# A change to a kernel

A Trainium2 kernel in raw Bass. Each change is traced through the code before it is run; then its result is given, and at the end why.

## The inputs

From the reference program:

~~~python
D_MODEL = 1024
BATCH = 1
SEQ = 512
DEPTH = 2
N_A_LAYERS = DEPTH // 2
N_B_LAYERS = DEPTH - N_A_LAYERS
D_FF = 4 * D_MODEL
NORM_EPS = 1e-6
NEG = -1e30
DIFF_HEAD_DIM = 64
DIFF_HEADS = D_MODEL // (2 * DIFF_HEAD_DIM)
Q_BLOCK = 128
REL_BUCKETS = 32
REL_MAX_DIST = 128
REL_HEADS = 2 * DIFF_HEADS
NSA_HEAD_DIM = 64
NSA_HEADS = D_MODEL // NSA_HEAD_DIM
NSA_KV_HEADS = 4
NSA_GROUP = NSA_HEADS // NSA_KV_HEADS
CMP_LEN = 32
CMP_STRIDE = 16
CMP_HIDDEN = 256
SLC_LEN = 64
SLC_TOPK = 16
SLC_FORCED_LOCAL = 2
FORCE_BONUS = 1e4
WINDOW = 512
NSA_Q_BLOCK = 32
NSA_IN_COLS = NSA_HEADS * NSA_HEAD_DIM + 3 * NSA_HEADS
KV_COLS = 6 * NSA_KV_HEADS * NSA_HEAD_DIM
DEPTH_2 = 1
D_MIX = D_MODEL
SSD_WIDTH = D_MIX // 2
SSD_HEAD_DIM = 64
SSD_HEADS = SSD_WIDTH // SSD_HEAD_DIM
SSD_GROUPS = 2
SSD_STATE = 128
SSD_CONV = 4
SSD_CHUNK = 128
ATTN_WIDTH = D_MIX // 4
ATTN_HEAD_DIM = 64
ATTN_HEADS = ATTN_WIDTH // ATTN_HEAD_DIM
ATTN_BLOCK = 128
CONV_KERNEL = 31
N_EXPERT_GROUPS = 4
def setup_inputs(seed=0):
    out = dict(first_inputs(seed))
    for name, value in second_inputs(seed + 1).items():
        if name != "x":
            out[name + "_2"] = value
    return out
def setup_inputs(seed=0):
    import zlib
    import numpy as np
    out = dict(_drawn_inputs(seed))
    spreads = {}
    factors = {'attn_norm': 4.241,
     'a_subln': 5.806,
     'kv_ada_b': 6.801,
     'kv_norm': 8.0,
     'cmp_pos': 4.323,
     'norm_mix_g_2': 5.763,
     'ssd_conv_b_2': 6.833,
     'ssd_d_2': 64.0,
     'ssd_norm_g_2': 8.0,
     'fox_f_bias_2': 48.872,
     'fox_norm_g_2': 8.0,
     'cm_conv_b_2': 8.0,
     'cm_ln_g_2': 8.0,
     'cm_ln_b_2': 8.0,
     'norm_ffn_g_2': 5.463,
     'b_router_group_2': 8.0,
     'b_router_expert_2': 8.0,
     'final_norm_g_2': 8.287}
    for name, (base, spread) in spreads.items():
        noise = np.random.default_rng([zlib.crc32(name.encode()), seed]).standard_normal(out[name].shape)
        drawn = base * np.exp(spread * noise) if base else spread * noise
        out[name] = __import__('jax').numpy.asarray(drawn.astype(out[name].dtype))
    for name, factor in factors.items():
        out[name] = (out[name] * factor).astype(out[name].dtype)
    return out
~~~

## The kernel

This version passes the check below. Parts that the changes do not touch are left out, as marked.

~~~python
import math
from contextlib import ExitStack
import numpy as np
import concourse.bass as bass
from concourse import mybir
F32 = mybir.dt.float32
I32 = mybir.dt.int32
U32 = mybir.dt.uint32
ACT = mybir.ActivationFunctionType
ALU = mybir.AluOpType
AX = mybir.AxisListType
P = 128
T = 512
NT = T // P
D = 1024
KT = D // P
CH = 4096
RING = 4
EPS = 1e-6
NEG = -1e30
HD = 64
SCALE = HD ** -0.5
DIFF_HEADS = 8
LAM_INIT = 0.8 - 0.6 * math.exp(0.0)
BUCKETS, MAX_DIST = 32, 128
NSA_G, NSA_R = 4, 4
N_CMP = 31
# ... lines 28 to 35 stand in the diff
PINNED = 2
ABSENT = 4096
ADA_A0 = 2
DIFF = 2 * DIFF_HEADS + 2
STREAM = {}
def stream_plan():
    at = 0
    for name, n in (("ada_a", ADA_A0), ("diff", DIFF), ("out_a", 2), ("mlp1_a", 16), ("mlp2_a", 16),
                    ("cmp", 3), ("nsa", 4 * NSA_G), ("out_b", 2), ("mlp1_b", 16), ("mlp2_b", 16),
                    ("mix", 6), ("out_m", 2)):
        STREAM[name] = (at, n)
        at += n
    return at
N_STREAM = stream_plan()
VEC = {}
def vec_plan():
    at = 0
    for name, n in (("c", 8), ("c2", 8), ("ada_b0", 48), ("ada_b1", 64), ("ada_b2", 48),
                    ("attn_norm0", 8), ("attn_norm1", 8), ("mlp_norm0", 8), ("mlp_norm1", 8),
                    ("kv_norm", 8), ("final_norm", 8), ("norm_mix", 8), ("norm_ffn", 8),
                    ("subln", 1), ("ssd_conv_w", 32), ("ssd_conv_b", 8),
                    ("ssd_norm_g", 4), ("ssd_d", 4), ("cm_conv_w", 62), ("cm_conv_b", 2),
                    ("cm_ln_g", 2), ("cm_ln_b", 2), ("fox_norm_g", 2), ("cmp_pos", 32),
                    ("dt_bias", 8), ("a_log", 8), ("f_bias", 4), ("b_rg", 4), ("b_re", 32),
                    ("lam", 256), ("w_gates", 8 * 48), ("w_route", 8 * 36),
                    ("cmp_w2k", 256), ("cmp_w2v", 128), ("rel_bias", 16)):
        VEC[name] = (at, n)
        at += n
    return at
N_VEC = vec_plan()
CON = {}
def con_plan():
    at = 0
    for name, n in (("ident", 128), ("tri_ones", 512), ("neg_upper_t", 128), ("neg_future", 128),
                    ("bucket", 512), ("cmp_neg", 128), ("cmp_ok", 128), ("tri_strict", 128),
                    ("prio4", 4), ("prio32", 32), ("lt32", 32), ("blk", OVER), ("tie", 32), ("tie_rows", 1), ("row", 1), ("iota", 128), ("flip", 128),
                    ("edge", BLOCKS + OVER + 1), ("token", 8), ("choice", 8)):
# ... lines 73 to 87 left out
class Phase:
# ... lines 89 to 92 left out
    def sem(self, name):
        s = self.stack.enter_context(self.nc.semaphore(name))
        self.sems.append(s)
# ... lines 96 to 101 left out
def fl(m, name, rows=P):
    at, n = VEC[name]
    return m.vec[0:rows, at:at + n]
# ... lines 105 to 109 left out
def load_stream(m, sp, n0, n1):
    first, count = STREAM["nsa"]
    for a, z, source, shift, width in ((0, first, m.stream, 0, CH), (first, first + count, m.d_nsa, first, 1024),
                                       (first + count, N_STREAM, m.stream, count, CH)):
        load_range(m, sp, max(n0, a), min(n1, z), source, shift, width)
def load_range(m, sp, n0, n1, source, shift, width):
    while n0 < n1:
        rounds = (n1 - n0) // RING
        if n0 >= RING and rounds >= 2:
            with sp.Fori(0, rounds) as i:
                for s in range(RING):
                    n = n0 + s
                    sp.wait_ge(m.free[n % RING], n // RING + i)
                    sp.dma_start(m.ring[:, n % RING, 0:width],
                                 source[bass.ds(n - shift + i * RING, 1), :, :].rearrange("o p n -> p (o n)")
                                 ).then_inc(m.full[n % RING], 16)
            n0 += rounds * RING
        else:
            if n0 >= RING:
                sp.wait_ge(m.free[n0 % RING], n0 // RING)
            sp.dma_start(m.ring[:, n0 % RING, 0:width], source[n0 - shift]).then_inc(m.full[n0 % RING], 16)
# ... lines 131 to 134 left out
def condition_rows(m):
    return m.big[:, 13568:13568 + D]
def modulation_tile(m, dve, n, j, row, out):
    w = m.ring[:, n % RING, j * D:(j + 1) * D]
    return dve.scalar_tensor_tensor(w, w, 1.0, row, ALU.mult, ALU.mult, accum_out=out)
# ... lines 140 to 146 left out
def phase_start(nc, m):
    at, n = STREAM["ada_a"]
    with Phase(nc) as ph:
# ... lines 150 to 157 left out
        with nc.Block(no_gpsimd_drain=True) as block:
            @block.sync
            def _(sp):
                sp.dma_start(m.vec[:], m.d_vec).then_inc(small, 16)
# ... lines 162 to 166 left out
            def _(act):
                act.wait_ge(small, 16)
                act.activation(sg, m.vec[:, 0:16], ACT.Exp, scale=-1.0).then_inc(sig, 1)
# ... lines 170 to 179 left out
                act.activation(m.st[:, 0:NT], m.ps[:, 3:3 + NT, 0], ACT.Sqrt, bias=m.eps[:, 0:1], scale=1.0 / D
# ... lines 181 to 186 left out
            def _(dve):
# ... lines 188 to 197 left out
                dve.tensor_tensor(m.cact[:], m.vec[:, 0:16], sg, ALU.mult).then_inc(sig, 1)
# ... lines 199 to 212 left out
                for c in range(n):
# ... lines 214 to 219 left out
                    dve.sem_inc(m.free[(at + c) % RING], 1)
# ... lines 221 to 244 left out
def inverse_rms_rows(m, pe_done, n, dve, c1, st, sums, width, asked, rooted):
# ... lines 246 to 249 left out
    dve.tensor_scalar(st, sums, 1.0 / width, EPS, ALU.mult, ALU.add).then_inc(asked, 1)
# ... lines 251 to 277 left out
def sum_squares(m, pe, out, parts):
    for i in range(NT):
        for j, (sq, factor) in enumerate(parts):
# ... lines 281 to 289 left out
    for _ in range(n):
        pe.matmul(m.ps[:, bank, 0:P], con(m, "ident"), con(m, "ident"), start=True, stop=True)
def scale_rows(m, dve, outs, scaled, tiles=range(KT)):
    for j, (_, out) in enumerate(outs):
# ... lines 294 to 296 left out
def shift_rows(act, outs, scaled, h_ok):
    for j, (shift, out) in enumerate(outs):
# ... lines 299 to 306 left out
def diff_order():
    order = [("head", 0), ("mod", 2), ("mod", 3), ("head", 1)]
    for h in range(1, DIFF_HEADS - 1):
        order += [("mod", c) for c in sorted(MOD_HEAD) if MOD_HEAD[c] == h] + [("head", h + 1)]
    return order
DIFF_ORDER = diff_order()
def phase_diff(nc, m):
    at, _ = STREAM["diff"]
# ... lines 315 to 330 left out
    width = [512, 384, 384]
# ... lines 332 to 335 left out
    place = lambda h, i, mm: 8 * h + 2 * rows.index(i) + mm
    heads = DIFF_HEADS
    with Phase(nc) as ph:
# ... lines 339 to 345 left out
        def weights(h):
            return at + DIFF_ORDER.index(("head", h))
        def taken(h):
            return [c for c in range(4, 12) if MOD_HEAD[c] == h]
        with nc.Block(no_gpsimd_drain=True) as block:
# ... lines 351 to 364 left out
            def _(pe):
# ... lines 366 to 418 left out
                def finish(h):
                    pe.wait_ge(comb, 4 * h + 4)
                    for c, kts in enumerate(turned):
# ... lines 422 to 469 left out
            def _(act):
# ... lines 471 to 500 left out
                for h in range(heads):
# ... lines 502 to 512 left out
                    for c in (0, 2):
# ... lines 514 to 516 left out
                        act.activation(aT[:, koff[c]:koff[c] + width[c]], m.ps[:, landing[c], 0:width[c]], ACT.Copy
# ... lines 518 to 524 left out
            def _(dve):
                c1 = Chain(dve, chn)
                def k_evac(h):
                    dve.wait_ge(proj, 3 * h + 3)
                    dve.sem_inc(m.free[weights(h) % RING], 1)
# ... lines 530 to 541 left out
                def first_rows(c):
                    n = at + DIFF_ORDER.index(("mod", c))
# ... lines 544 to 548 left out
                    dve.sem_inc(m.free[n % RING], 1)
                    c1.link(first_gains(m, dve, c1, 2 * c, 2 * c + 2))
                    scale_rows(m, dve, outs, hs, (2 * c, 2 * c + 1))
                def modulate(c, j):
                    n = at + DIFF_ORDER.index(("mod", c))
# ... lines 554 to 557 left out
                    if j == 3:
                        dve.wait_ge(mod_done, 4 * (c - 1))
                        dve.sem_inc(m.free[n % RING], 1)
# ... lines 561 to 565 left out
                for h in range(heads):
# ... lines 567 to 589 left out
                    dve.tensor_copy(aT[:, koff[1]:koff[1] + width[1]], m.ps[:, landing[1], 0:width[1]]).then_inc(tr_d, 1)
# ... lines 591 to 596 left out
def phase_residual(nc, m, name, actT, gate, gains, parts=(), silu=()):
# ... lines 598 to 600 left out
    pairs = [(c, q) for c in range(2) for q in range(2)]
# ... lines 602 to 605 left out
    p1_all = m.tmp[:, 0:4 * H]
    u2, u3, u4 = (m.tmp[:, 4 * H + H * j:5 * H + H * j] for j in range(3))
    results = [m.tmp[:, 7 * H:8 * H], m.rs[:, 0:H], m.rs[:, H:2 * H]]
    b11, b12, b21, b22 = actT[:, 0:4, 0:H], actT[:, 0:4, H:T], actT[:, 4:8, 0:H], actT[:, 4:8, H:T]
    def quarters(p):
        c, q = pairs[p]
# ... lines 612 to 616 left out
    def out_of(name, p):
        if name in ("P1", "P2"):
            return m.ps[:, 2 * (p // 2) + (name == "P2"), H * (p % 2):H * (p % 2) + H]
        return m.ps[:, 4 + (5 * p + late.index(name)) % 4, 0:H]
    def order_of(name, p):
        return {"P1": p + 1, "P2": p + 5}[name] if name in ("P1", "P2") else 8 + 5 * p + late.index(name) + 1
    with Phase(nc) as ph:
# ... lines 624 to 630 left out
        with nc.Block(no_gpsimd_drain=True) as block:
# ... lines 632 to 638 left out
            def _(pe):
# ... lines 640 to 642 left out
                def ready(k):
                    if parts:
                        pe.wait_ge(normed, k + 1)
                    if k in silu:
                        pe.wait_ge(active, silu.index(k) + 1)
# ... lines 648 to 660 left out
                for p, (c, q) in enumerate(pairs):
# ... lines 662 to 668 left out
                for p in range(4):
# ... lines 670 to 680 left out
                    if p == 2:
                        pe.wait_ge(prod, order_of("P3", 1))
                        pe.sem_inc(m.free[at % RING], 1)
# ... lines 684 to 696 left out
                pe.sem_inc(m.free[(at + 1) % RING], 1)
# ... lines 698 to 709 left out
            def _(act):
                for j, k in enumerate(silu):
# ... lines 712 to 717 left out
                for j in range(8):
                    c, q = pairs[j // 2]
# ... lines 720 to 725 left out
                act.activation(m.st[:, 0:NT], m.ps[:, 0, 0:NT], ACT.Sqrt, bias=m.eps[:, 0:1], scale=1.0 / D).then_inc(rooted, 1)
            @block.vector
            def _(dve):
# ... lines 729 to 734 left out
                def sums(p):
                    c, q = pairs[p]
# ... lines 737 to 757 left out
                for j, (gain, scale) in enumerate(gains):
# ... lines 759 to 773 left out
                for p, (c, q) in enumerate(pairs):
# ... lines 775 to 800 left out
def phase_mlp(nc, m, name1, name2, shift, gate, cvec, mod_out, mod_bias, width, gains, inner=None):
    hid = m.big[:, :].rearrange("p (f t) -> p f t", f=32)
    tiles = width // P
    crow = m.tmp[:, 0:D]
# ... lines 805 to 809 left out
    def modulation(dve, n, j0, j1, o, done, total):
# ... lines 811 to 813 left out
        for j in range(j0, min(j1, tiles)):
            w = m.ring[:, slot, j * D:(j + 1) * D]
            dve.scalar_tensor_tensor(w, w, 1.0, crow, ALU.mult, ALU.mult, accum_out=mod_out[:, o + j:o + j + 1]).then_inc(done, 1)
        if j1 == 4:
            dve.wait_ge(done, total)
            dve.sem_inc(m.free[slot], 1)
# ... lines 820 to 823 left out
    p1, u2, u3, u4 = (m.tmp[:, 1024 + H * j:1024 + H * (j + 1)] for j in range(4))
    bank = dict(P1=0, P6=1, P5=2, P7=3, P2=4, P4=5, P3=6)
    b11, b12, b21, b22 = m.hT[:, 0:4, 0:H], m.hT[:, 0:4, H:T], m.hT[:, 4:8, 0:H], m.hT[:, 4:8, H:T]
    pairs = [(c, q) for c in range(8) for q in range(2)]
    def position(i, name):
        if i < 2 and name in ("P1", "P2"):
            return 2 * i + int(name[1])
        if i < 2:
            return 4 + 5 * i + ("P6", "P5", "P7", "P4", "P3").index(name) + 1
        return PRODUCTS * i + ("P1", "P6", "P5", "P7", "P2", "P4", "P3").index(name) + 1
# ... lines 834 to 850 left out
    factors = m.tmp[:, 1024:1040].rearrange("p (f c) -> p f c", c=2)
    either = m.tmp[:, 1040:1044].rearrange("p (f c) -> p f c", c=2)
# ... lines 853 to 864 left out
    with Phase(nc) as ph:
# ... lines 866 to 880 left out
        with nc.Block(no_gpsimd_drain=True) as block:
# ... lines 882 to 895 left out
            def _(pe):
# ... lines 897 to 907 left out
                for i in range(2):
                    a11, a12, a21, a22 = quarters(*pairs[i])
# ... lines 910 to 913 left out
                for i, (c, q) in enumerate(pairs):
# ... lines 915 to 920 left out
                    if i and q == 0:
                        pe.wait_ge(prod, PRODUCTS * i)
                        pe.sem_inc(m.free[chunk1(c - 1)[0]], 1)
# ... lines 924 to 949 left out
                pe.wait_ge(prod, PRODUCTS * len(pairs))
                pe.sem_inc(m.free[chunk1(7)[0]], 1)
# ... lines 952 to 956 left out
                def products(s, names):
# ... lines 958 to 963 left out
                    for name in names:
# ... lines 965 to 970 left out
                        if first and not half:
                            for taken in dict(P1=[p1_ok], P6=[u2_ok], P5=[u4_ok, c22], P7=[u3_ok], P2=[c11], P4=[c21],
                                              P3=[c12])[name]:
                                pe.wait_ge(taken, len(pairs))
# ... lines 975 to 983 left out
                def released(chunk):
                    pe.wait_ge(prod2, PRODUCTS * 4 * (chunk + 1))
                    pe.sem_inc(m.free[chunk2(chunk // 4, chunk % 4)[0]], 1)
# ... lines 987 to 1024 left out
            def _(act):
# ... lines 1026 to 1033 left out
                for i, (c, q) in enumerate(pairs):
# ... lines 1035 to 1059 left out
                if inner is None:
                    act.wait_ge(summed, 4)
                    act.activation(m.st[:, 0:NT], sums_at[:, 0, :], ACT.Sqrt, bias=m.eps[:, 0:1], scale=1.0 / D).then_inc(rooted, 1)
                else:
                    act.wait_ge(whole, 1)
                    act.activation(m.st[:, 0:NT], m.st[:, 0:NT], ACT.Sqrt, bias=m.eps2[:], scale=1.0 / D).then_inc(rooted, 1)
                    act.activation(m.st[:, NT:2 * NT], m.st[:, NT:2 * NT], ACT.Sqrt, bias=m.eps[:, 0:1], scale=1.0 / D
                                   ).then_inc(rooted, 1)
            @block.vector
            def _(dve):
# ... lines 1070 to 1088 left out
                sums_a(*pairs[0])
# ... lines 1090 to 1092 left out
                sums_b(*pairs[0], 0)
                dve.wait_ge(cond_ok, 1)
                for i, (c, q) in enumerate(pairs):
# ... lines 1096 to 1107 left out
                    if i + 1 < len(pairs):
                        sums_a(*pairs[i + 1])
# ... lines 1110 to 1117 left out
                    if i + 1 < len(pairs):
                        sums_b(*pairs[i + 1], i + 1)
                        ada(c, 2 * q + 1, 2 * q + 2)
                c2 = Chain(dve, chn2)
                def sums(s):
# ... lines 1123 to 1129 left out
                    if s == 0:
                        dve.wait_ge(prod, PRODUCTS * len(pairs))
# ... lines 1132 to 1192 left out
                if inner is not None:
                    dve.wait_ge(c11, len(pairs))
# ... lines 1195 to 1201 left out
                for s, (half, c, k) in enumerate(steps):
# ... lines 1203 to 1214 left out
                for j, (gain, scale) in enumerate(gains):
# ... lines 1216 to 1230 left out
def phase_cmp(nc, m):
    at, _ = STREAM["cmp"]
# ... lines 1233 to 1238 left out
    with Phase(nc) as ph:
# ... lines 1240 to 1250 left out
        with nc.Block(no_gpsimd_drain=True) as block:
# ... lines 1252 to 1260 left out
            def _(pe):
# ... lines 1262 to 1279 left out
                pe.sem_inc(m.free[at % RING], 1)
                pe.wait_ge(split, 16)
                for s in range(2):
# ... lines 1283 to 1292 left out
                    pe.sem_inc(m.free[(at + 1 + s) % RING], 1)
                pe.wait_ge(act1, 1)
                pe.matmul(m.ps[:, 7, 0:192], con(m, "flip"), m.tmp[:, 0:192], start=True, stop=True).then_inc(gl, 1)
# ... lines 1296 to 1308 left out
            def _(act):
# ... lines 1310 to 1312 left out
                act.activation(m.tmp[:, 0:192], m.ps[:, 4, 0:192], ACT.Sigmoid).then_inc(act1, 1)
# ... lines 1314 to 1340 left out
def phase_nsa(nc, m):
    at, _ = STREAM["nsa"]
# ... lines 1343 to 1354 left out
    t = m.tmp
# ... lines 1356 to 1363 left out
    width = [512, 384, 384]
# ... lines 1365 to 1368 left out
    place = lambda n, i, h: 8 * n + 2 * rows.index(i) + h
# ... lines 1370 to 1373 left out
    with Phase(nc) as ph:
# ... lines 1375 to 1382 left out
        with nc.Block(no_gpsimd_drain=True) as block:
# ... lines 1384 to 1401 left out
            def _(pe):
# ... lines 1403 to 1458 left out
                def transposes(n):
# ... lines 1460 to 1465 left out
                    for c, kts in enumerate(turned):
# ... lines 1467 to 1529 left out
            def _(act):
                def evac(g, v):
                    j = pieces[v]
                    act.wait_ge(proj, 4 * g + v + 1)
                    act.sem_inc(m.free[(at + j) % RING], 1)
# ... lines 1535 to 1557 left out
                for n in range(units):
# ... lines 1559 to 1569 left out
                    for c in range(3):
# ... lines 1571 to 1573 left out
                        act.activation(aT[:, 0, koff[c]:koff[c] + width[c]], m.ps[:, landing(c, 0), 0:width[c]],
# ... lines 1575 to 1585 left out
            def _(dve):
# ... lines 1587 to 1640 left out
                for n in range(units):
# ... lines 1642 to 1654 left out
                    for c in range(3):
# ... lines 1656 to 1658 left out
                        dve.tensor_copy(aT[:, 1, koff[c]:koff[c] + width[c]], m.ps[:, landing(c, 1), 0:width[c]]).then_inc(tr_d, 1)
MIX = {}
def mix_plan():
# ... lines 1662 to 1666 left out
    MIX["free"] = (at, 16384 - at)
# ... lines 1668 to 1672 left out
def phase_mix(nc, m):
    at, _ = STREAM["mix"]
# ... lines 1675 to 1683 left out
    sg = m.tmp[:, 0:1024].rearrange("p (j t) -> p j t", j=2)
    hn = lambda a: a.rearrange("p (r l) -> p r l", r=4)
    r0, f0 = MIX["raw"][0], MIX["free"][0]
# ... lines 1687 to 1689 left out
    btok = m.tmp[:, 0:256].rearrange("p (s n) -> p s n", s=2)
    er = m.tmp[:, 512:1536].rearrange("p (s n) -> p s n", s=2)
    prev = m.tmp[:, 1536:2048].rearrange("p (g n) -> p g n", g=2)
# ... lines 1693 to 1698 left out
    sqa = [m.tmp[:, 512 * j:512 * j + 512] for j in range(3)]
    sqb = m.tmp[:, 1536:2048]
# ... lines 1701 to 1715 left out
    width = [512, 384, 384]
    rows = (3, 2, 1, 0)
    turned = ((0,), (1,), (2, 3))
    place = lambda n, i, h: 8 * n + 2 * rows.index(i) + h
# ... lines 1720 to 1724 left out
    with Phase(nc) as ph:
# ... lines 1726 to 1740 left out
        with nc.Block(no_gpsimd_drain=True) as block:
# ... lines 1742 to 1749 left out
            def _(pe):
                def piece(n, k0, k1):
# ... lines 1752 to 1772 left out
                    if k1 == KT:
                        last.then_inc(tile_in, 1)
                        if j == 3:
                            pe.wait_ge(tile_in, n + 1)
                            pe.sem_inc(m.free[(at + c) % RING], 1)
# ... lines 1778 to 1842 left out
                def transposes(n):
                    pe.wait_ge(scaled, 8 * n + 8)
                    for c, kts in enumerate(turned):
# ... lines 1846 to 1884 left out
                pe.sem_inc(m.free[at % RING], 1)
# ... lines 1886 to 1948 left out
            def _(act):
# ... lines 1950 to 1987 left out
                def copies(n):
                    for c in range(3):
# ... lines 1990 to 1992 left out
                        act.activation(aT[0][:, koff[c]:koff[c] + width[c]], m.ps[:, landing(c, 0), 0:width[c]],
# ... lines 1994 to 2063 left out
            def _(dve):
# ... lines 2065 to 2139 left out
                def copies(n):
                    for c in range(3):
# ... lines 2142 to 2144 left out
                        dve.tensor_copy(aT[1][:, koff[c]:koff[c] + width[c]], m.ps[:, landing(c, 1), 0:width[c]]).then_inc(tr_d, 1)
# ... lines 2146 to 2215 left out
                        dve.wait_ge(yd, n + 1)
                        if c == 0:
                            dve.wait_ge(expd, 4)
                            dve.tensor_copy(prev[:, g, :], m.ps[:, 7, 0:256]).then_inc(stn, 1)
                        else:
                            hp = prev[:, g, :].rearrange("p (r d) -> p r d", r=4)
                            c1.link(dve.tensor_tensor(hp, hp, cd[:, c, 4 * g:4 * g + 4, None].to_broadcast([P, 4, HD]), ALU.mult))
                            dve.tensor_tensor(prev[:, g, :], prev[:, g, :], m.ps[:, 7, 0:256], ALU.add).then_inc(stn, 1)
                    else:
                        dve.wait_ge(yd, n + 1)
                        for j in range(2):
                            dve.scalar_tensor_tensor(m.oT[:, 2 * g + j, :], xbc[:, 2 * g + j, :], fl(m, "ssd_d")[:, 2 * g + j:2 * g + j + 1],
                                                     m.ps[:, 2 + j, :], ALU.mult, ALU.add).then_inc(fin, 1)
                dve.wait_ge(fin, 4)
                z_gate(0)
                bias(0, rows)
                dve.wait_ge(mean_in, 1)
                dve.tensor_scalar(mean, m.ps[:, 1, :], 1.0 / 256, None, ALU.mult).then_inc(cent, 1)
                dve.wait_ge(cent, 1)
                for j in range(2):
                    dve.tensor_tensor(m.oT[:, 6 + j, :], cv[:, j, :], mean, ALU.subtract).then_inc(cent, 1)
                bias(1, rows[0:2])
                z_gate(1)
                scale(0)
                bias(1, rows[2:4])
                copies(0)
                z_gate(2)
                scale(1)
                add_pair(0)
                add_pair(1)
                z_gate(3)
                copies(1)
                add_pair(2)
                dve.wait_ge(rooted, 1)
# ... lines 2250 to 2258 stand in the diff
            stages += [("g", t + 1), ("u", t + 1)]
        elif t + 1 == BLOCKS:
            stages += [("g", t), ("u", t)]
# ... lines 2262 to 2271 stand in the diff
def load_expert(m, sp, i):
    kind, t, rank = LOADS[i]
    e = rank
# ... lines 2275 to 2282 stand in the diff
    rows = m.big[:, 8192:12288].rearrange("p (i n) -> p i n", i=NT)
    s = m.tmp
    at = [0]
    def take(n):
        at[0] += n
        return s[:, at[0] - n:at[0]]
    cmp = take(OVER * EXPERTS).rearrange("p (b e) -> p b e", b=OVER)
    bex = take(OVER)
    incl = take(EXPERTS)
    lg3 = take(NT * 36).rearrange("p (i n) -> p i n", i=NT)
    gl, el = lg3[:, :, 0:EGROUPS], lg3[:, :, EGROUPS:36]
    gq = take(NT * EGROUPS).rearrange("p (i n) -> p i n", i=NT)
    ge = take(NT * EGROUPS).rearrange("p (i n) -> p i n", i=NT)
    hot = [take(NT * EXPERTS).rearrange("p (i n) -> p i n", i=NT) for _ in range(2)]
    both = take(NT * EXPERTS).rearrange("p (i n) -> p i n", i=NT)
    sl = take(NT * EXPERTS).rearrange("p (i n) -> p i n", i=NT)
    sl2 = take(NT * EXPERTS).rearrange("p (i n) -> p i n", i=NT)
    sc = take(NT * 8).rearrange("p (j i) -> p j i", j=8)
    cnt, over, start, tmp32, key, rank, base, cap, jump, less, more, at_rank = (take(EXPERTS) for _ in range(12))
    key_rows, rank_rows = take(1), take(1)
    ahead = take(NT * EXPERTS).rearrange("p (i n) -> p i n", i=NT)
    first = take(NT)
    nbc = take(2)
    assert at[0] <= 2048
    pick = m.big[:, 13312:13824].rearrange("p (i n) -> p i n", i=NT)
    PL = BLOCKS + OVER
    row_of = m.big[:, 12288:13312].rearrange("p (n r) -> p n r", n=2 * NT)
    step = m.big[:, 13824:13824 + 8 * (PL + 1)].rearrange("p (n b) -> p n b", n=2 * NT)
    in_block = m.big[:, 14080:14080 + 8 * PL].rearrange("p (n b) -> p n b", n=2 * NT)
    table = m.big[:, 15360:15360 + 24 * PL].rearrange("p (n v b) -> p n v b", n=2 * NT, v=3)
    block_of = take(2 * NT)
    xt0 = expert_rows(m)[:, 0, :]
    bufs = weight_buffers(m)
    ident = con(m, "ident")
    bc = lambda a, n: a[:, :, None].to_broadcast([P, NT, n])
    ibc = lambda a, n: a[:, None, :].to_broadcast([P, NT, n])
    with Phase(nc) as ph:
# ... lines 2320 to 2327 left out
        with nc.Block(no_gpsimd_drain=True) as block:
            @block.tensor
            def _(pe):
# ... lines 2331 to 2375 left out
                for j in range(2):
                    pe.wait_ge(m.wfull[j], 16)
                    for k in range(KT):
# ... lines 2379 to 2386 left out
                        pe.matmul(m.ps[:, 2 + j, :], xt0[:, k * P:(k + 1) * P], bufs[j][:, k * 512:(k + 1) * 512],
# ... lines 2388 to 2407 left out
            def _(dve):
# ... lines 2409 to 2413 left out
                bias = m.vec[:, VEC["b_rg"][0]:VEC["b_rg"][0] + 36]
# ... lines 2415 to 2453 left out
                c1.link(dve.scalar_tensor_tensor(key, cnt, float(EXPERTS), con(m, "tie"), ALU.mult, ALU.add))
# ... lines 2455 to 2457 left out
                dve.tensor_scalar(less[0:EXPERTS, :], key[0:EXPERTS, :], key_rows[0:EXPERTS, 0:1], None, ALU.is_lt).then_inc(compared, 1)
                c1.link(dve.tensor_scalar(more[0:EXPERTS, :], key[0:EXPERTS, :], key_rows[0:EXPERTS, 0:1], None, ALU.is_gt))
# ... lines 2460 to 2470 left out
                c1.link(dve.tensor_scalar(cap, rank, float(FULL), -float(P // 2), ALU.is_ge, ALU.mult))
# ... lines 2472 to 2480 left out
                c1.link(dve.tensor_scalar(base, rank, float(P // 2), float(FULL * P // 2), ALU.mult, ALU.add))
# ... lines 2482 to 2488 left out
                c1.link(dve.tensor_scalar(start, start, float(P), float(BLOCKS * P), ALU.mult, ALU.add))
# ... lines 2490 to 2503 left out
                for n, a in enumerate((con(m, "token"), con(m, "choice"), m.wts[:].rearrange("p j i -> p (j i)"))):
# ... lines 2505 to 2516 left out
                c1.link(dve.tensor_tensor(cmp, con(m, "blk")[:, :, None].to_broadcast([P, OVER, EXPERTS]),
                                          incl[:, None, :].to_broadcast([P, OVER, EXPERTS]), ALU.is_ge))
                c1.link(dve.tensor_reduce(bex, cmp, AX.X, ALU.add))
                c1.link(dve.tensor_scalar(bex, bex, float(EXPERTS - 1), None, ALU.min))
                c1.link(dve.tensor_copy(m.bexp[:, 0:OVER], bex))
                c1.link(dve.tensor_copy(m.bexp[:, OVER:OVER + 1], incl[:, EXPERTS - 1:EXPERTS]))
            @block.sync
            def _(sp):
                for i in range(HELD_EARLY, WBUF):
                    if LOADS[i][2] >= PINNED:
                        sp.wait_ge(ordered, 1)
                    if i == 7:
                        sp.wait_ge(tr, NT)
                    elif i == 8:
                        sp.wait_ge(xpick, 2)
                        sp.wait_ge(m.written, 16 * NT)
                    load_expert(m, sp, i)
            @block.gpsimd
            def _(pool):
                pool.wait_ge(m.written, 16 * NT)
                pool.wait_ge(xpick, 2)
                pool.wait_ge(slotted, 1)
                for t in (1, 2):
                    gather_rows(m, pool, gathered_rows(m)[t % 2], PLACES[t]).then_inc(m.xin[t % 2], 16)
def phase_experts(nc, m):
    b = m.big
    bufs = weight_buffers(m)
    two = lambda o, n: b[:, o:o + 2 * n].rearrange("p (s n) -> p s n", s=2)
    xb = gathered_rows(m)
    xt = expert_rows(m)
    hid = [m.vec[:, D:D + 512], m.rs[:]]
    unused = CON["tri_ones"][0] + D
    ht = [m.zero[:], m.con[:, unused:unused + 512]]
    y = two(12288, 1024)
# ... lines 2551 to 2557 stand in the diff
            "xtr", "xa", "xd", "g_ok", "u_ok", "sil", "hid_ok", "htr", "ht_ok", "dn", "ya", "yb"))
        turned, kept, spread_ok, loose, placed, joined = (sem(x) for x in (
            "turned", "kept", "spread_ok", "loose", "placed", "joined"))
        yo = [sem(f"yo{j}") for j in range(2)]
        yin = [sem(f"yin{j}") for j in range(NT)]
        tail = FinalNorm(m, sem)
        def weights(kind, t):
            return [i for i, x in enumerate(LOADS) if x[:2] == (kind, t)]
        with nc.Block(no_gpsimd_drain=True) as block:
            @block.sync
# ... lines 2568 to 2574 stand in the diff
                sp.wait_ge(xtr, last)
                sp.dma_start(final_gain(m), m.d_final).then_inc(m.gain_in, 16)
                sp.wait_ge(dn, last)
                for s in range(2):
                    sp.wait_ge(yo[s], 16 * ((last + 1 - s) // 2))
                for i in range(NT):
                    for j in range(2):
                        sp.dma_start(yrows[j][:, i, :], m.d_yt[j * T + i * P:j * T + (i + 1) * P, :]).then_inc(yin[i], 16)
                tail.store(sp, 0)
            @block.gpsimd
            def _(pool):
                pool.wait_ge(m.zfill, 32)
                for t in range(BLOCKS):
                    if 3 <= t + 2 < BLOCKS:
                        pool.wait_ge(xtr, t + 1)
                        gather_rows(m, pool, xb[t % 2], PLACES[t + 2]).then_inc(m.xin[t % 2], 16)
                    if t < last:
                        pool.wait_ge(ya, t + 1)
                        pool.wait_ge(yb, t + 1)
                        col = BLOCKS + OVER + PLACES[t]
                        pool.indirect_dma_start(m.d_yt, bass.IndirectOffsetOnAxis(ap=m.idx[:, col:col + 1], axis=0),
                                                y[:, t % 2, :], None, bounds_check=2 * T - 1, oob_is_err=False
                                                ).then_inc(yo[t % 2], 16)
            @block.tensor
            def _(pe):
                def product(kind, t, outs, left, k, width):
                    own = weights(kind, t)
                    for c, out in enumerate(outs):
# ... lines 2603 to 2609 stand in the diff
                    s = t % 2
                    pe.wait_ge(m.xin[s], 16 * ((t + 1) // 2))
                    if t >= 3:
                        pe.wait_ge(kept, min(t - 2, KT))
                    for k in range(KT):
                        ins = pe.transpose(m.ps[:, k // 4, (k % 4) * P:(k % 4 + 1) * P], xb[s][:, k * P:(k + 1) * P], ident)
                    ins.then_inc(xtr, 1)
                    pe.wait_ge(xa, t + 1)
# ... lines 2618 to 2624 stand in the diff
                def down(t):
                    s = t % 2
                    pe.wait_ge(hid_ok, t + 1)
                    for k in range(4):
                        ins = pe.transpose(m.ps[:, 0, k * P:(k + 1) * P], hid[s][:, k * P:(k + 1) * P], ident)
                    ins.then_inc(htr, 1)
                    if 1 <= t <= KT:
                        for i in range(NT):
                            ins = pe.transpose(m.ps[:, 1, i * P:(i + 1) * P], m.xT[:, t - 1, i * P:(i + 1) * P], ident)
# ... lines 2634 to 2640 stand in the diff
                    for k in range(4):
                        ins = product("d", t, [m.ps[:, 6, :], m.ps[:, 7, :]], ht[s], k, D)
                    ins.then_inc(dn, 1)
                for done in (xtr, g_ok, u_ok):
                    pe.sem_inc(done, 1)
                for t in range(BLOCKS):
                    if 1 <= t + 1 < last:
                        front(t + 1)
                    elif t == last:
                        front(t)
                    down(t)
                pe.wait_ge(spread_ok, 1)
                for h, done in enumerate((ya, yb)):
                    pe.wait_ge(done, BLOCKS)
                    for i in range(NT):
                        pe.matmul(m.ps[:, 2 * i + h, :], spread[:, i * P:(i + 1) * P], y[:, last % 2, h * 512:(h + 1) * 512],
                                  start=True, stop=True).then_inc(loose, 1)
            @block.scalar
            def _(act):
                def x_half(t):
                    act.wait_ge(xtr, t + 1)
                    act.activation(xt[:, t % 2, 0:512], m.ps[:, 0, :], ACT.Copy).then_inc(xa, 1)
                def gate(t):
                    act.wait_ge(g_ok, t + 1)
                    act.activation(hid[t % 2], m.ps[:, 2 + 2 * (t % 2), :], ACT.Silu).then_inc(sil, 1)
                def hid_turned(t):
                    act.wait_ge(htr, t + 1)
                    act.activation(ht[t % 2], m.ps[:, 0, :], ACT.Copy).then_inc(ht_ok, 1)
                act.sem_inc(xa, 1)
                act.wait_ge(m.zfill, 32)
                gate(0)
                for t in range(last - 1):
                    x_half(t + 1)
                    hid_turned(t)
# ... lines 2675 to 2682 left out
            def _(dve):
# ... lines 2684 to 2696 left out
                def rows_out(t):
                    s = t % 2
                    dve.wait_ge(dn, t + 1)
                    if 2 <= t:
                        dve.wait_ge(yo[s], 16 * (t // 2))
                    for h, done in enumerate((ya, yb)):
                        dve.scalar_tensor_tensor(y[:, s, h * 512:(h + 1) * 512], m.ps[:, 6 + h, :],
                                                 m.wt[:, PLACES[t]:PLACES[t] + 1], gate_rows(m)[:, h * 512:(h + 1) * 512],
                                                 ALU.mult, ALU.mult).then_inc(done, 1)
                dve.sem_inc(xd, 1)
                product(0)
                for i in range(NT):
                    ins = dve.tensor_scalar(spread[:, i * P:(i + 1) * P], con(m, "iota"), float(i * P),
                                            m.xf[:, PLACES[last]:PLACES[last] + 1], ALU.add, ALU.is_equal)
                ins.then_inc(spread_ok, 1)
                x_half(1)
                for t in range(last - 1):
                    product(t + 1)
                    tile_turned(t)
                    if t + 2 < last:
                        x_half(t + 2)
                    rows_out(t)
                rows_out(last - 1)
                x_half(last)
                product(last)
                for n in range(2 * NT):
                    if n == 5:
                        rows_out(last)
                    i, j = divmod(n, 2)
                    dve.wait_ge(yin[i], 32)
                    c1.link(dve.tensor_tensor(token_rows(m, i), token_rows(m, i), yrows[j][:, i, :].rearrange(
                        "p (k q) -> p k q", k=KT), ALU.add))
                for h in range(2):
                    for i in range(NT):
                        dve.wait_ge(loose, NT * h + i + 1)
                        add_rows(m, dve, i, h).then_inc(joined, 1)
                        if h and i:
# ... lines 2734 to 2740 stand in the diff
def gate_rows(m):
    at = CON["tri_ones"][0]
    return m.con[:, at:at + D]
def final_gain(m):
    return gathered_rows(m)[(BLOCKS - 2) % 2]
def token_rows(m, i):
    return m.xT[:, :, i * P:(i + 1) * P]
def add_rows(m, dve, i, h):
    own = m.xT[:, 4 * h:4 * h + 4, i * P:(i + 1) * P]
    return dve.tensor_tensor(own, own, m.ps[:, 2 * i + h, :].rearrange("p (k q) -> p k q", k=4), ALU.add)
class FinalNorm:
    def __init__(self, m, sem):
        self.m = m
        self.squared, self.rooted, self.inverse, self.ready = (sem(x) for x in ("squared", "rooted", "inverse", "ready"))
        self.out = m.ring[:, (N_STREAM + 1) % RING, :].rearrange("p (i n) -> p i n", i=NT)
    def root_table(self, act):
        act.activation(self.m.st[:, 4:5], self.m.st[:, 4:5], ACT.Sqrt)
    def squares(self, act, joined, before):
        m = self.m
        for i in range(NT):
            act.wait_ge(joined, before + NT + i + 1)
            act.activation(m.tmp[:, D:2 * D].rearrange("p (k q) -> p k q", k=KT), token_rows(m, i), ACT.Square,
                           accum_out=m.st[:, i:i + 1]).then_inc(self.squared, 1)
            act.wait_ge(self.squared, i + 1)
            act.activation(m.st[:, i:i + 1], m.st[:, i:i + 1], ACT.Sqrt, bias=m.eps[:, 0:1], scale=1.0 / D
                           ).then_inc(self.rooted, 1)
    def scaled(self, dve, i, again):
        m = self.m
        dve.wait_ge(self.rooted, i + 1)
        dve.reciprocal(m.st[:, i:i + 1], m.st[:, i:i + 1]).then_inc(self.inverse, 1)
        dve.wait_ge(self.inverse, i + 1)
        if i == 0:
            dve.wait_ge(m.gain_in, 16)
        dve.scalar_tensor_tensor(self.out[:, i, :].rearrange("p (k q) -> p k q", k=KT), token_rows(m, i), m.st[:, i:i + 1],
# ... lines 2775 to 2780 left out
def phase_over_blocks(nc, m):
    b = m.big
    bufs = weight_buffers(m)[0:2] + [m.oT[:].rearrange("p k t -> p (k t)")]
    x, y = gathered_rows(m)[BLOCKS % 2 ^ 1], b[:, 10240:11264]
    xt, hid, ht, spread = b[:, 14336:15360], b[:, 12288:12800], b[:, 13312:13824], m.tmp[:, 0:T]
    ident = con(m, "ident")
    with Phase(nc) as ph:
        sem = ph.sem
        xtr, xa, xd, g_ok, u_ok, sil, hid_ok, htr, ht_ok, dn, ya, yb, xin, spread_ok, loose, joined = (sem(s) for s in (
            "xtr", "xa", "xd", "g_ok", "u_ok", "sil", "hid_ok", "htr", "ht_ok", "dn", "ya", "yb", "xin", "spread_ok",
            "loose", "joined"))
        wfull = [sem(f"wover{j}") for j in range(3)]
        tail = FinalNorm(m, sem)
        with nc.Block(no_gpsimd_drain=True) as block:
            @block.sync
            def _(sp):
                for n in range(OVER):
# ... lines 2798 to 2800 left out
                    for j, w in enumerate((m.d_gate, m.d_up, m.d_down)):
                        sp.dma_start(bufs[j], w[bass.ds(e, 1), :, :].rearrange("o p n -> p (o n)")).then_inc(wfull[j], 16)
# ... lines 2803 to 2806 left out
            def _(pool):
                for n in range(OVER):
                    if n:
                        pool.wait_ge(xtr, n)
                    gather_rows(m, pool, x, BLOCKS + n).then_inc(xin, 16)
            @block.tensor
            def _(pe):
                for n in range(OVER):
# ... lines 2815 to 2822 left out
                    for j, done in ((0, g_ok), (1, u_ok)):
                        pe.wait_ge(wfull[j], 16 * (n + 1))
                        for k in range(KT):
                            ins = pe.matmul(m.ps[:, 2 + j, :], xt[:, k * P:(k + 1) * P], bufs[j][:, k * 512:(k + 1) * 512],
# ... lines 2827 to 2833 left out
                    pe.wait_ge(wfull[2], 16 * (n + 1))
                    for k in range(4):
                        for h in range(2):
                            ins = pe.matmul(m.ps[:, 6 + h, :], ht[:, k * P:(k + 1) * P],
                                            bufs[2][:, k * D + h * 512:k * D + (h + 1) * 512], start=(k == 0), stop=(k == 3))
                    ins.then_inc(dn, 1)
                    pe.wait_ge(spread_ok, n + 1)
                    for h, done in enumerate((ya, yb)):
# ... lines 2842 to 2846 left out
            def _(act):
                for n in range(OVER):
# ... lines 2849 to 2854 left out
                tail.squares(act, joined, 2 * NT * (OVER - 1))
            @block.vector
            def _(dve):
                for n in range(OVER):
                    place = BLOCKS + n
# ... lines 2860 to 2871 left out
                    for h, done in enumerate((ya, yb)):
# ... lines 2873 to 2883 left out
def phase_overflow(nc, m):
    blocks = nc.values_load(m.bexp[0:1, OVER:OVER + 1], min_val=0, max_val=OVER)
# ... lines 2886 to 2893 left out
def build(nc, A, out=None, upto=99, debug=None):
    m = Mem()
    m.d_vec, m.d_con, m.d_x, m.d_nsa = A["vec"], A["con"], A["x"], A["nsa"]
    m.d_gate, m.d_up, m.d_down = A["gate"], A["up"], A["down"]
    m.d_final, m.d_out = A["final"], out
    m.d_xt = nc.dram_tensor("token_rows", (T, D), F32).ap()
    m.d_yt = nc.dram_tensor("expert_rows", (2 * T, D), F32).ap()
# ... lines 2901 to 2903 left out
    skew = bass.AP(tensor=rel.tensor, offset=0, ap=[[640, 16], [1, P], [1, T]])
    m.rel_tab = lambda i: skew[bass.ds(i, 1), :, :].rearrange("o p j -> p (o j)")
    with ExitStack() as ctx:
# ... lines 2907 to 2911 left out
        m.tmp = sb("tmp", [P, 2048])
        m.rs = sb("rs", [P, T])
        m.vec = sb("vec", [P, N_VEC])
# ... lines 2915 to 2928 left out
        m.gain_in = ctx.enter_context(nc.semaphore("gain_in"))
        m.rel_out = ctx.enter_context(nc.semaphore("rel_out"))
        m.rel_in = [ctx.enter_context(nc.semaphore(f"rel_pair{j}")) for j in range(2)]
        m.wfull = [ctx.enter_context(nc.semaphore(f"wfull{j}")) for j in range(WBUF)]
# ... lines 2933 to 2938 left out
        m.idx = sb("idx", [P, 2 * (BLOCKS + OVER)], U32)
        m.xf = sb("xf", [P, BLOCKS + OVER])
        m.wt = sb("wt", [P, BLOCKS + OVER])
        m.order = sb("order", [P, EXPERTS], I32)
        m.zero = sb("zero", [P, T])
        m.bexp = sb("bexp", [P, OVER + 1], I32)
# ... lines 2945 to 2953 left out
        m.free = [ctx.enter_context(nc.semaphore(f"free{i}")) for i in range(RING)]
# ... lines 2955 to 2983 left out
def chunks(w, width=512):
    w = np.asarray(w)
    n = w.shape[1] // width
    out = np.zeros((n, P, CH), w.dtype)
    out[:, :, :8 * width] = w.reshape(8, P, n, width).transpose(2, 1, 0, 3).reshape(n, P, 8 * width)
    return out
def output_rows(w, width=512):
    w = np.asarray(w)
    n = w.shape[1] // width
    out = np.zeros((n, P, CH), w.dtype)
    out[:, :, :width // P * D] = w.T.reshape(n, width // P, P, D).transpose(0, 2, 1, 3).reshape(n, P, width // P * D)
# ... lines 2995 to 3003 left out
def arrays_of(I):
    I = {k: np.asarray(v) for k, v in I.items()}
    out = {}
    w = np.asarray(I["ada_w"][0]).reshape(D, 48, P)
    in_turn = [a + k for k in range(8) for a in (0, 8)] + list(range(16, 48))
    ada0 = output_rows(w[:, in_turn].reshape(D, 48 * P))
    w = I["a_w_in"][0].reshape(D, 3, DIFF_HEADS, P)
    heads = np.concatenate([chunks(pad_cols(w[:, :, h].reshape(D, 384), 512)) for h in range(DIFF_HEADS)])
    ada1 = output_rows(np.concatenate([I["ada_w"][1], I["kv_ada_w"]], 1))
    ada2 = output_rows(I["ada_w_2"][0], 384)
    parts = [ada0[:2], np.stack([(heads if kind == "head" else ada0)[j] for kind, j in DIFF_ORDER]), chunks(I["a_w_out"][0]),
             interleave(chunks(I["mlp_w1"][0]), ada1[:8]), interleave(mlp_down(I["mlp_w2"][0]), ada1[8:])]
    wkv = I["w_kv"].reshape(D, 6, NSA_G, HD)
    wq = I["b_w_in"][0][:, :1024].reshape(D, NSA_G, 256)
    parts.append(chunks(wkv[:, 0:2].reshape(D, 512)))
    cw = I["cmp_w1"].reshape(2, 16, P, 256)
    parts.append(cw.transpose(0, 2, 1, 3).reshape(2, P, CH))
    nsa = [np.concatenate([wq[:, g]] + [wkv[:, 2 + j, g] for j in range(4)], 1) for g in range(NSA_G)]
    out["nsa"] = np.concatenate(nsa, 1).reshape(8, P, 4 * NSA_G, P).transpose(2, 1, 0, 3).reshape(-1, P, 1024)
    parts.append(chunks(I["b_w_out"][0]))
# ... lines 3024 to 3029 left out
    parts.append(chunks(I["w_out_2"][0]))
# ... lines 3031 to 3034 left out
    out["down"] = I["w_down_2"][0].reshape(EXPERTS, 4, P, D).transpose(0, 2, 1, 3).reshape(EXPERTS, P, CH)
    out["x"] = np.ascontiguousarray(I["x"][0].T)
    vec = np.zeros((P, N_VEC), np.float32)
    def put(name, a):
# ... lines 3039 to 3041 left out
        vec[:a.shape[0], at:at + n] = a
# ... lines 3043 to 3051 left out
    out["final"] = np.broadcast_to(I["final_norm_g_2"].reshape(1, D), (P, D))
# ... lines 3053 to 3073 left out
    out["vec"] = vec
# ... lines 3075 to 3101 left out
    cput("blk", np.broadcast_to(np.arange(OVER), (P, OVER)))
    tie = EXPERTS - 1.0 - np.arange(EXPERTS)
    tie[:PINNED] += (PINNED - np.arange(PINNED)) * float(1 << 17)
# ... lines 3105 to 3108 left out
    cput("edge", np.broadcast_to(P * np.arange(BLOCKS + OVER + 1), (P, BLOCKS + OVER + 1)))
# ... lines 3110 to 3114 left out
def kernel(**inputs):
# ... lines 3116 to 3119 left out
    A = {name[3:]: nc.dram_tensor(name, a.shape, mybir.dt.from_np(a.dtype), kind="ExternalInput").ap()
         for name, a in arrays.items()}
    out = nc.dram_tensor("out", (T, D), F32, kind="ExternalOutput").ap()
# ... lines 3123 to 3125 left out
~~~

## The check

Each version is built for the chip and then run in the instruction-level simulator with its race detector on. The run must end, and the outputs must be finite and agree with the reference within bounds. A version can fail by a data race, a semaphore race, a deadlock, NaN or inf, wrong values, a read of memory that it has not written, or a refusal by the build. The simulator fills memory that was never written with NaN and refuses most reads of bytes that still belong to an earlier tile.

## Change 1, to the kernel above

~~~diff
--- before.py
+++ after.py
@@ -28,8 +28,8 @@
 SSD_HEADS = 8
 EXPERTS, EGROUPS, EPG = 32, 4, 8
 D_EXP = 512
-OVER = 9
-FULL = 8
+OVER = 11
+FULL = 6
 PAIRS = (EXPERTS - FULL) // 2
 BLOCKS = FULL + PAIRS
 WBUF = 9
@@ -2250,9 +2250,12 @@
                 dve.reciprocal(m.st[:, 0:16], m.st[:, 0:16])
 HELD_EARLY = 4
 def load_order():
-    places = [0, 1]
-    for i in range(PAIRS // 2):
-        places += [FULL + 2 * i, PINNED + i, FULL + 2 * i + 1]
+    pairs = list(range(FULL, BLOCKS))
+    fulls = list(range(PINNED, FULL))
+    places = [0, pairs[0], pairs[1], 1]
+    rest = [((i + 0.5) / (len(pairs) - 2), p) for i, p in enumerate(pairs[2:])]
+    rest += [((i + 0.5) / len(fulls), p) for i, p in enumerate(fulls)]
+    places += [p for _, p in sorted(rest)]
     stages = [("g", 0), ("u", 0)]
     for t in range(BLOCKS):
         if t + 1 < BLOCKS - 1:
@@ -2262,10 +2265,21 @@
         stages.append(("d", t))
     loads = [(kind, t, r) for kind, t in stages for r in ranks_of(places[t])]
     pinned = [x for x in loads if x[2] < PINNED]
-    return places, pinned + [x for x in loads if x[2] >= PINNED]
+    return places, pinned + [x for x in loads if x[2] >= PINNED], stages
 def ranks_of(place):
     return [place] if place < FULL else [2 * place - FULL, 2 * place - FULL + 1]
-PLACES, LOADS = load_order()
+PLACES, LOADS, STAGES = load_order()
+def buffer_order():
+    used_up, holds, count = [-1] * WBUF, [None] * WBUF, [0] * WBUF
+    homes = []
+    for i, (kind, t, _) in enumerate(LOADS):
+        j = min(range(WBUF), key=lambda j: (used_up[j], j))
+        count[j] += 1
+        homes.append((j, count[j], holds[j]))
+        used_up[j], holds[j] = STAGES.index((kind, t)), i
+    free = sorted(range(WBUF), key=lambda j: (used_up[j], j))
+    return homes, free[0:2]
+HOMES, FREE = buffer_order()
 def weight_buffers(m):
     return [m.big[:, 0:CH], m.big[:, CH:2 * CH]] + [m.ring[:, (N_STREAM + j) % RING, :] for j in range(RING)] + [
         m.oT[:].rearrange("p k t -> p (k t)"), m.hT[:].rearrange("p k t -> p (k t)"), m.big[:, 2 * CH:3 * CH]]
@@ -2275,8 +2289,8 @@
     if rank >= PINNED:
         e = sp.value_load(m.order[0:1, rank:rank + 1], min_val=0, max_val=EXPERTS - 1)
     w = {"g": m.d_gate, "u": m.d_up, "d": m.d_down}[kind]
-    sp.dma_start(weight_buffers(m)[i % WBUF], w[bass.ds(e, 1), :, :].rearrange("o p n -> p (o n)")
-                 ).then_inc(m.wfull[i % WBUF], 16)
+    j = HOMES[i][0]
+    sp.dma_start(weight_buffers(m)[j], w[bass.ds(e, 1), :, :].rearrange("o p n -> p (o n)")).then_inc(m.wfull[j], 16)
 def expert_rows(m):
     return m.big[:, 14336:16384].rearrange("p (s n) -> p s n", s=2)
 def phase_route(nc, m):
@@ -2551,7 +2565,7 @@
     ident = con(m, "ident")
     spread = m.tmp[:, 0:T]
     last = BLOCKS - 1
-    yrows = [bufs[j % WBUF].rearrange("p (i n) -> p i n", i=NT) for j in (len(LOADS) - 8, len(LOADS) - 7)]
+    yrows = [bufs[j].rearrange("p (i n) -> p i n", i=NT) for j in FREE]
     with Phase(nc) as ph:
         sem = ph.sem
         xtr, xa, xd, g_ok, u_ok, sil, hid_ok, htr, ht_ok, dn, ya, yb = (sem(x) for x in (
@@ -2568,7 +2582,7 @@
             def _(sp):
                 stage = {"g": g_ok, "u": u_ok, "d": dn}
                 for i in range(WBUF, len(LOADS)):
-                    kind, t, _ = LOADS[i - WBUF]
+                    kind, t, _ = LOADS[HOMES[i][2]]
                     if t or kind == "d":
                         sp.wait_ge(stage[kind], t + 1)
                     load_expert(m, sp, i)
@@ -2603,7 +2617,7 @@
                         for h, i in enumerate(own):
                             a, z = (0, P) if len(own) == 1 else (64 * h, 64 * h + 64)
                             ins = pe.matmul(out[a:z, :], left[:, k * P + a:k * P + z],
-                                            bufs[i % WBUF][:, k * width + c * 512:k * width + (c + 1) * 512],
+                                            bufs[HOMES[i][0]][:, k * width + c * 512:k * width + (c + 1) * 512],
                                             start=(k == 0), stop=(k == (KT if width == 512 else 4) - 1))
                     return ins
                 def front(t):
@@ -2618,7 +2632,7 @@
                     pe.wait_ge(xd, t + 1)
                     for j, (kind, done) in enumerate((("g", g_ok), ("u", u_ok))):
                         for i in weights(kind, t):
-                            pe.wait_ge(m.wfull[i % WBUF], 16 * (i // WBUF + 1))
+                            pe.wait_ge(m.wfull[HOMES[i][0]], 16 * HOMES[i][1])
                         for k in range(KT):
                             ins = product(kind, t, [m.ps[:, 2 + 2 * s + j, :]], xt[:, s, :], k, 512)
                         ins.then_inc(done, 1)
@@ -2634,7 +2648,7 @@
                         ins.then_inc(turned, 1)
                     pe.wait_ge(ht_ok, t + 1)
                     for i in weights("d", t):
-                        pe.wait_ge(m.wfull[i % WBUF], 16 * (i // WBUF + 1))
+                        pe.wait_ge(m.wfull[HOMES[i][0]], 16 * HOMES[i][1])
                     if t:
                         pe.wait_ge(ya, t)
                         pe.wait_ge(yb, t)
@@ -2734,7 +2748,7 @@
                             tail.scaled(dve, i - 1, 0)
                 tail.scaled(dve, NT - 1, 0)
 def gathered_rows(m):
-    return [m.vec[:, 0:D], m.tmp[:, D:2 * D]]
+    return [m.tmp[:, D:2 * D], m.vec[:, 0:D]]
 def gather_rows(m, pool, out, place):
     return pool.indirect_dma_start(out, None, m.d_xt, bass.IndirectOffsetOnAxis(ap=m.idx[:, place:place + 1], axis=0),
                                    bounds_check=T - 1, oob_is_err=False)
~~~

### Trace

1. Hunks in order.
   - Constants: OVER 9→11, FULL 8→6. PAIRS becomes 13 and BLOCKS 19 (was 20).
   - `load_order`: a new `places` list, and it also returns `stages`.
   - `buffer_order`: `HOMES` and `FREE` replace `i % WBUF`.
   - `load_expert`: buffer and `m.wfull` index come from `HOMES[i][0]`.
   - `yrows`: buffers from `FREE`.
   - Sync loop: waits on the previous holder `HOMES[i][2]`.
   - Tensor product and its two `wfull` waits: `HOMES` index and count.
   - `gathered_rows`: the two buffers change places.

2. Places. `pairs` = 6..18 and `fulls` = 2..5. The head is [0, 6, 7, 1]. Pair keys (i+.5)/11 are .045, .136, … .955; full keys are .125, .375, .625, .875. Sorted rest: 8, 2, 9, 10, 11, 3, 12, 13, 14, 4, 15, 16, 17, 5, 18. That makes 19 entries, each place once. `ranks_of(6)` = [6, 7] and `ranks_of(18)` = [30, 31], so 32 ranks × 3 kinds = 96 loads.

3. Is OVER = 11 enough? A pair rank overflows above 64 rows, and the 1024 choices allow at most 15 experts with 65. Pinned experts may be nearly empty, so ranks 2..5 absorb four and 11 overflow. The same count for FULL=8 gives 15−6 = 9, the old constant. Consistent.

4. Row numbering. `base` = 64·rank + 64·FULL gives 384+384 = 768 = 6·128 at rank 6, the first pair block. Rank 31 gives 2368 = 18·128+64, the second half of block 18. `start` begins at `BLOCKS * P` = 2432. No gap or overlap.

5. Route scratch in `big`, with PL = 30. `step` ends at 13824+8·31 = 14072, below `in_block` at 14080. `in_block` ends at 14080+240 = 14320, below `xt0` at 14336. `table` ends at 15360+720 = 16080, within 16384. All fit.

6. Route scratch in `tmp`. Offsets: cmp 0:352, bex to 363, incl to 395, lg3 to 539, gq and ge to 571, hot to 827, both to 955, sl 955:1083, sl2 to 1211, sc to 1243, the twelve to 1627, key and rank rows to 1629, ahead to 1757, first to 1761, nbc to 1763, block_of to 1771. The assert holds.
   The gather writes `tmp[:, D:2D]` after `slotted`; does the 66-column shift push a live array over 1024? Only part of `sl` newly crosses. The printed arithmetic at the end of the vector block uses cmp, bex and incl, all below 395. `sl`'s readers are left out, so a small doubt stays.

7. Stage indices: g0=0, u0=1, g1=2, u1=3, d0=4, g2=5, u2=6, d1=7, g3=8, u3=9, d2=10, g4=11, u4=12, d3=13. The end is g17=50, u17=51, d16=52, d17=53, g18=54, u18=55, d18=56. The tensor loop runs `front(t + 1)` then `down(t)` while t+1 < 18, then d17, then `front(18)`, `down(18)`. This matches `STAGES`.

8. First loads. Pinned: g0, u0, d0, g3, u3, d3 as i = 0..5; then g1 (ranks 6, 7) and u1 (rank 6) as i = 6..8. All `used_up` start at −1, so i takes buffer i. Route's `bufs[0]`, `bufs[1]` still hold g0 and u0. The guards `i == 7` (hT) and `i == 8` (big 2CH:3CH) still guard buffers 7 and 8. Rank 1 needs no `ordered`; i = 6 waits for it. The block issuing the first four is left out; `load_expert` resolves them.

9. i=9 (u1, rank 7) takes buffer 0 after g0, with no wait, as g0 ran in the earlier phase. i=10 (g2) takes buffer 1 after u0. i=11 takes buffer 6 and waits `g_ok` ≥ 2. i=12 takes 7; i=13 takes 0 and waits `u_ok` ≥ 2; i=14 takes 8. i=15 (d1) takes buffer 2 and waits `dn` ≥ 1, for which d0's own weights need only load 2.
   Can a load wait for a stage that needs a later load? Pinned loads are all issued first and the rest follow stage order. At most one same-stage load plus four pinned holders can have `used_up` at or above the current stage, so among nine buffers an earlier stage is always the minimum. No cycle arises.

10. `wfull`. `HOMES[i][1]` counts loads per buffer, so the wait is 16·count on a semaphore per buffer. The next DMA on that buffer waits for the stage that used it, and that stage comes after PE's wait. The Trainium skill's DMA page warns of two DMAs in flight sharing a semaphore; here each has one in flight. Each stage semaphore is incremented by the last matmul, and that page set states matmuls complete in program order. Closed.

11. `FREE`. After the pinned holders retire, allocation goes by oldest stage. The last nine loads are d16, d16 (place 17 is a pair), d17 (place 5), then two each of g18, u18, d18. The two lowest `used_up` are both 52. Sync waits `dn` ≥ last = 18, meaning `down(17)` is done, so both buffers are finished. If `tail.out` (buffer 3) coincided with one, the `yrows` adds come earlier on Vector with `c1.link` and `loose` waits before `tail.scaled`. Closed.

12. Parity of the gathers. Route gathers t=1 into vec and t=2 into tmp. `front(18)` waits `xin[0]` ≥ 16·9, and t = 2, 4, …, 18 are nine gathers. Pool at t=16 waits `xtr` ≥ 17, which is front 16 done with xb[0].
   `final_gain` is `gathered_rows(m)[17 % 2]` = vec, last read by `front(17)`; `xtr` ≥ 18 covers that. No later gather targets vec. Without the swap the gain would sit in tmp, where `squares` writes. `phase_over_blocks` takes index 19%2^1 = 0 = tmp, so the gain survives there too.

13. Parity of y. `last % 2` = 0; `rows_out(18)` waits `yo[0]` ≥ 144, and stores t = 0..16 even are nine. Sync's waits are 19//2 = 9 and 18//2 = 9, matching nine odd stores. `loose` reads y slot 0 after `ya` and `yb` reach 19, and the place is `PLACES[last]` = 18 for both `spread` and `m.wt`.

14. Space. con grows 3 columns, idx 2, xf 1, wt 1, bexp 2: 36 bytes a partition. `gate_rows` and the `unused` slice sit at con 128:1664, before `blk` and `edge`, so they do not shift onto live constants.

15. Weighing. No fault follows from the printed lines. The riskiest new access is the `yrows` load into `FREE` buffers, closed by `sp.wait_ge(dn, last)` covering d16; next is `sl` crossing column 1024, whose readers are left out. The forecast is a pass.

Verdict before the run: it passes the check (chance of passing: 88 in 100).

### Result

The version passed the check. It also gave the right result on a Trainium2 chip.

## Why change 1 passed

A near version failed with a data race:

~~~text
RaceCondition: Single-core race (core 0)
READ(tmp) without proper synchronization with prior op WRITE(tmp) which is Activation instruction #937, but this READ is only synchronized with Activation instructions through #936.
Prior Instruction I-17012 : ACT Activation wait:S[joined]>=6 out=[dt.float32@tmp_set+1024:[[2048, 128], [1, 1024]], dt.float32@st_set+1:[[32, 128], [1, 1]]] in=[dt.float32@xT_set+128:[[4096, 128], [512, 8], [1, 128]], 0, 1, 0] func=ActivationFunctionType.Square  update:S[squared]++1
[cut]
~~~

From that version to this one:

~~~diff
--- before.py
+++ after.py
@@ -2749,5 +2749,5 @@
                 tail.scaled(dve, NT - 1, 0)
 def gathered_rows(m):
-    return [m.vec[:, 0:D], m.tmp[:, D:2 * D]]
+    return [m.tmp[:, D:2 * D], m.vec[:, 0:D]]
 def gather_rows(m, pool, out, place):
     return pool.indirect_dma_start(out, None, m.d_xt, bass.IndirectOffsetOnAxis(ap=m.idx[:, place:place + 1], axis=0),
~~~

The easiest place to break was the parity of `final_gain`, which returns `gathered_rows(m)[(BLOCKS - 2) % 2]`. With FULL 8 and OVER 9, BLOCKS was 20: index 0, and the old list put `m.vec[:, 0:D]` there. With FULL 6, BLOCKS is 19 and the index is 1. The line `return [m.tmp[:, D:2 * D], m.vec[:, 0:D]]` keeps the gain in `vec`.

The near version lacks only that line, so its gain lands in `tmp` columns 1024:2048. `squares` writes those columns for every i as Square output.

Its message names the write: ACT Square with `wait:S[joined]>=6`, out `tmp_set+1024`, accumulating into `st_set+1`, which is i = 1. The reader is cut from the message. It is likely the vector engine's `scalar_tensor_tensor` in `tail.scaled(dve, 0, 0)`, whose gain operand stands in left-out lines. That call waits `rooted` ≥ 1, which covers only i = 0's two activations, so Square i = 1 is unordered with it. Square i = 0 could also already have overwritten the gain (not run as a value check).

The deciding rule, that a read must be ordered after a conflicting prior write, comes from the message; the gain's address comes from the code.

The trace in hindsight. Step 12 decided it: "Without the swap the gain would sit in tmp, where `squares` writes" is the near version's fault. Step 15 ranked `yrows` as the riskiest access; the near run shows the gain's buffer was the exposed one.

Step 6 is false in "only part of `sl` newly crosses". Under OVER 9, `sl2` began at 1017, so its first 7 columns cross 1024 too; `sl` was 889:1017 and is now 955:1083.

Steps 3 and 6 leaned on left-out routing lines, step 8 on the left-out first four loads, and step 12 on the left-out gain operand. The simulator pass settles the `sl` doubt and the wait order for the inputs run; nothing printed shows whether those inputs reach the overflow bound of 11.

To carry over. When a block count changes parity, recompute every `% 2` buffer choice derived from it, here `final_gain`, the over-block `x` and the y slot `last % 2`, and check which later writer shares the chosen columns.
